# A change to a kernel

A Trainium2 kernel in raw Bass. Each change is traced through the code before it is run; then its result is given, and at the end why.

## The inputs

From the reference program:

~~~python
D_MODEL = 1024
BATCH = 1
SEQ = 1024
DEPTH = 1
N_META = 16
GRID_W = 64
BRANCH_W = D_MODEL // 2
D_MIX = 3 * BRANCH_W
NORM_EPS = 1e-6
NA_HD = 64
NA_HEADS = BRANCH_W // NA_HD
WIN_R = 8
WIN_C = 16
GLA_HEADS = 4
GLA_DV = BRANCH_W // GLA_HEADS
GLA_DK = GLA_DV // 2
GLA_KW = GLA_HEADS * GLA_DK
GLA_LR = 16
GLA_NORMALIZER = 16.0
GLA_CHUNK = 64
GLA_NORM_EPS = 1e-5
RW_N = 64
RW_HEADS = BRANCH_W // RW_N
RW_W_LORA = 64
RW_A_LORA = 64
RW_V_LORA = 32
RW_GN_EPS = 64e-5
CONV_W = 3
NA_COLS = 4 * BRANCH_W
GLA_COLS = 2 * GLA_KW + 2 * BRANCH_W + 2 * GLA_LR
RW_SHIFT_COLS = 3 * BRANCH_W + 2 * RW_W_LORA + 2 * RW_A_LORA
RW_COLS = RW_SHIFT_COLS + BRANCH_W
P_IN = NA_COLS + GLA_COLS + RW_COLS
_first_inputs = first_inputs
_narrow_inputs = first_inputs
DEPTH_2 = 2
N_MIXERS = 2
HEAD_DIM = 64
N_Q_HEADS = D_MODEL // HEAD_DIM
N_KV_HEADS = N_Q_HEADS // 4
GQA_GROUP = N_Q_HEADS // N_KV_HEADS
WINDOW = 128
BLOCK = 128
ROT_DIM = HEAD_DIM // 4
ROPE_THETA = 500000.0
def setup_inputs(seed=0):
    out = dict(first_inputs(seed))
    for name, value in second_inputs(seed + 1).items():
        if name != "x":
            out[name + "_2"] = value
    return out
def setup_inputs(seed=0):
    import zlib
    import numpy as np
    out = dict(_drawn_inputs(seed))
    spreads = {}
    factors = {'attn_sink_2': 64.0, 'lru_b_rgate_2': 55.421, 'lru_b_igate_2': 33.595}
    for name, (base, spread) in spreads.items():
        noise = np.random.default_rng([zlib.crc32(name.encode()), seed]).standard_normal(out[name].shape)
        drawn = base * np.exp(spread * noise) if base else spread * noise
        out[name] = __import__('jax').numpy.asarray(drawn.astype(out[name].dtype))
    for name, factor in factors.items():
        out[name] = (out[name] * factor).astype(out[name].dtype)
    return out
~~~

## The kernel

This version passes the check below. Parts that the changes do not touch are left out, as marked.

~~~python
from contextlib import ExitStack, contextmanager
import numpy as np
import concourse.bass as bass
from concourse import mybir
F32 = mybir.dt.float32
I32 = mybir.dt.int32
U32 = mybir.dt.uint32
ALU = mybir.AluOpType
ACT = mybir.ActivationFunctionType
AX = mybir.AxisListType
P = 128
D = 1024
KD = D // P
SEQ = 1024
META = 16
CH = 64
X0 = CH
M0 = X0 - META
COLS = X0 + SEQ
NT = SEQ // P
NC = SEQ // CH
# ... lines 22 to 37 left out
NE, FF, CAP = 16, 1024, 128
HALF_FF = FF // 2
SLABS = 24
# ... lines 41 to 43 left out
        self.sem, self.n = sem, 0
    def up(self, by=1):
        self.n += by
        return self.sem, by
    def now(self):
        return self.sem, self.n
class Core:
    def __init__(self, nc, ctx):
        self.nc, self.phases = nc, 0
        self.constants_done = Tally(ctx.enter_context(nc.semaphore("constants_done")))
        self.first_in = [Tally(ctx.enter_context(nc.semaphore(f"first_in{i}"))) for i in range(2)]
# ... lines 55 to 64 left out
        self.nc, self.ctx, self.own, self.number, self.tallies = k.nc, ctx, sb, k.phases, []
    def sb(self, name, shape, dt=F32):
        return self.own(name, shape, dt)
    def sem(self, name):
        t = Tally(self.ctx.enter_context(self.nc.semaphore(f"{name}_{self.number}")))
        self.tallies.append(t)
        return t
# ... lines 72 to 74 left out
        for first in [n for n in numbers if n - 1 not in numbers]:
# ... lines 76 to 89 left out
        st = Stage(k, sb, ctx)
        yield st
        st.restart()
def constants(k, sb):
    gp, done = k.nc.gpsimd, k.constants_done
    c = {name: sb(name, [P, P], F32) for name in ("ident", "ones", "before", "after", "upto", "from")}
    c.update((name, sb(name, [P, CH], F32)) for name in ("upto64", "from64"))
# ... lines 97 to 103 left out
        gp.affine_select(out=ap, in_=ap, compare_op=ALU.is_ge, fill=0.0, base=base, pattern=[[col, cols]],
                         channel_multiplier=part).then_inc(*done.up())
# ... lines 106 to 112 left out
    k.first = [sb(f"first_block{i}", [P, KD, P], F32) for i in range(2)]
# ... lines 114 to 136 left out
    for _ in range(n):
        pe.matmul(bank[:, 0:P], k.idle_source[:, :], k.idle_source[:, :])
NORM_SPANS = 1
def block_one_norm(k, c, ps, io, hnT, sb):
    nc = k.nc
    with stage(k, sb) as st:
# ... lines 143 to 149 left out
        squared, logged, rooted = st.sem("squared"), st.sem("logged"), st.sem("rooted")
        scaled, turned, stored = st.sem("scaled"), st.sem("turned"), st.sem("hnT_stored")
        rows = [META if t == NT else P for t in ORDER]
        col = [slice(M0, X0) if t == NT else slice(X0 + t * P, X0 + (t + 1) * P) for t in ORDER]
        src = [io["meta"] if t == NT else io["x"][0, t * P:(t + 1) * P, :] for t in ORDER]
        bank = lambda i, half: ps[2 * (i % 3) + half]
# ... lines 156 to 224 left out
    for j, (col, n) in enumerate(spans):
# ... lines 226 to 239 left out
def attention_branch(k, c, ps, io, hnT, mix, sb):
    nc = k.nc
    with stage(k, sb) as st:
        NP, RING, TILES = BW // P, 4, 16
# ... lines 244 to 252 left out
        ROWS = (((0, 4, 4), (5, 8, 4)), ((0, 0, 4), (5, 4, 7)), ((1, 0, 11),), ((1, 0, 8),))
        BIAS_ROWS, BIAS_COLS = 12, 48
        wb = k.first + [st.sb(f"w_block{i}", [P, KD, P]) for i in range(2, RING)]
# ... lines 256 to 259 left out
        gate = st.sb("na_gate", [P, NP, SEQ])
# ... lines 261 to 273 left out
        w_in = [st.sem(f"na_w_in{i}") for i in range(RING)]
        projected, copied, sig, gated = st.sem("projected"), st.sem("copied"), st.sem("gate_sigmoid"), st.sem("gated")
        vturned, vcopied = st.sem("v_turned"), st.sem("v_copied")
        scored, chain, maxed, exped, inverted, spread = (st.sem(name) for name in (
# ... lines 278 to 281 left out
        V, K, Q, G = range(4)
        first_col = (2 * BW, BW, 0, 3 * BW)
        span_of = (SPANS, SPANS, SEQ_SPANS, SEQ_SPANS)
        blocks = [(V, 0), (K, 0), (Q, 0), (G, 0), (G, 1), (G, 2)]
# ... lines 286 to 289 left out
        for b, (kind, p) in enumerate(blocks):
# ... lines 291 to 300 left out
        def spans_done(b):
            kind, p = blocks[b]
# ... lines 303 to 307 left out
        def bank(i):
            return ps[2 * (i // 2 % 3) + i % 2]
# ... lines 310 to 365 left out
        def images_ready(p, rb):
            done = [2 * (3 * len(ROWS[x]) + (x in (1, 2))) for x in range(4)]
# ... lines 368 to 563 left out
        def gate_scalar(ac, p):
            for j in range(2):
                s = at[G, p][1] + j
                ac.wait_ge(projected.sem, s + 1 - NORM_SPANS)
                ac.activation(gate[:, p, 512 * j:512 * j + 512], bank_of(s)[:, :], ACT.Sigmoid).then_inc(*sig.up())
        def fill_scalar(ac, t):
# ... lines 570 to 572 left out
            kind = V if lo < 24 else K if lo < 48 else Q
# ... lines 574 to 606 left out
        def gate_vector(ve, p):
            for j in range(2):
                s = slice(512 * j, 512 * j + 512)
                ve.wait_ge(sig.sem, 2 * p + j + 1)
                ve.tensor_tensor(gate[:, p, s], bank_of(at[G, p][1] + j)[:, :], gate[:, p, s], ALU.mult).then_inc(*gated.up())
# ... lines 612 to 628 left out
        def vector(ve):
# ... lines 630 to 638 left out
            for t in range(steps + 3):
# ... lines 640 to 651 left out
                if t < steps:
                    u = t % 3
                    p, rb, _ = item(2 * t)
# ... lines 655 to 675 left out
def keep_masks(st, gp, done):
# ... lines 677 to 679 left out
    for d, at in ((0, 0), (1, CH - 1)):
        gp.memset(keep[:, d, :].rearrange("p (c t) -> p c t", t=CH)[:, :, at:at + 1], 0.0).then_inc(*done.up())
    return keep
def chunk_sums(ve, out, x, keep, d):
    if d == 0:
        return [ve.tensor_tensor_scan(out[:, :], keep[:, 0, :], x[:, :], 0.0, ALU.mult, ALU.add)]
    back = slice(COLS - 1, X0 - 1, -1)
    return [ve.tensor_tensor_scan(out[:, 0:X0], keep[:, 0, 0:X0], x[:, 0:X0], 0.0, ALU.mult, ALU.add),
# ... lines 688 to 694 left out
    return ap.rearrange("p (c t) -> p c t", t=CH)
HANDED_OVER = 2
def gla_branch(k, c, ps, io, hnT, mix, sb):
# ... lines 698 to 703 stand in the diff
        gd, up = st.sb("gla_gd", [48, COLS]), st.sb("gla_up", [48, 2 * P])
        upb, ng, eps = st.sb("gla_up_bias", [P, 2, 2]), st.sb("gla_norm", [P, 1]), st.sb("gla_eps", [P, 1])
        V = [st.sb(f"gla_v{x}", [P, NC + 1, P]) for x in range(2)]
        swapped = [st.sb(f"gla_v_swapped{x}", [P, NC + 1, P]) for x in range(2)]
        lw, cum, tmp, qe, ke = ([st.sb(f"gla_{n}{d}", [P, COLS]) for d in range(2)]
                                for n in ("log_decay", "sums", "tmp", "qe", "ke"))
        dec = [[st.sb(f"gla_dec{x}{d}", [P, NC + 1]) for d in range(2)] for x in range(2)]
        kT, A = [st.sb(f"gla_kt{x}", [P, 2, RB, CH]) for x in range(2)], st.sb("gla_at", [P, 2, NC, CH])
        S = [st.sb(f"gla_state{d}", [P, NC + 2, P]) for d in range(2)]
        mask = st.sb("gla_mask", [P, 2, CH])
        gate, o = st.sb("gla_gate", [P, 2, SEQ]), st.sb("gla_out", [P, 2, SEQ])
        g, small_in = st.sem("gla_setup"), st.sem("gla_small_in")
        w_in, v_in = [st.sem(f"gla_w_in{i}") for i in range(3)], st.sem("gla_v_in")
        made, emptied = st.sem("made"), [st.sem(f"emptied{b}") for b in range(3)]
        lowered, logged, logsig, summed = (st.sem(n) for n in ("lowered", "logged", "log_sigmoid", "summed"))
        grown, ended = st.sem("grown"), st.sem("ended")
        scored, masked, turned, turn_copied, outer, decayed, chain = (st.sem(n) for n in (
# ... lines 721 to 726 stand in the diff
        units += [("low", 0, j, d) for j in range(3) for d in range(2)]
        units += [("v", 0, j, 0) for j in range(2, 5)] + [("k", 0, j, 0) for j in range(3)] + [("q", 0, j, 0) for j in range(2)]
# ... lines 729 to 735 stand in the diff
            if name[0] == "gd" and name[2] in k.low_banks:
# ... lines 737 to 743 stand in the diff
            if before:
                pe.wait_ge(emptied[u % 3].sem, before)
        def ready(engine, *name):
            engine.wait_ge(made.sem, number[name] + 1)
        def done(*name):
            return emptied[number[name] % 3].up()
        def emptied_by(*name):
            u = number[name]
            return emptied[u % 3].sem, sum(reads(units[x]) for x in range(u % 3, u + 1, 3))
# ... lines 753 to 756 left out
        blocks = []
        for p in range(PAIRS):
            blocks += [("k", p, base + 256 + p * P), ("q", p, base + p * P)]
        for p in range(PAIRS):
            blocks += [("gate", 2 * p + h, base + 2 * BW + p * 256 + h * P) for h in range(2)]
# ... lines 762 to 771 stand in the diff
            col = RW0 + 3 * BW + i * P
            sp.dma_start(k.first[i][:, :, :], w3[:, :, col:col + P]).then_inc(*k.first_in[i].up(16))
        def load_values(sp, p):
# ... lines 775 to 785 stand in the diff
            for d in range(2):
                sp.dma_start(up[32 * d:32 * d + 16, :], io["gla_g_up"][0][d]).then_inc(*small_in.up(16))
            sp.dma_start(upb[:, :, :], io["gla_g_b_cols"].rearrange("p (d b) -> p d b", d=2)).then_inc(*small_in.up(16))
            sp.dma_start(ng[:, :], io["gla_norm_g_cols"]).then_inc(*small_in.up(16))
            for i in range(3):
                load_block(sp, i)
            load_values(sp, 1)
# ... lines 793 to 799 stand in the diff
                sp.wait_ge(mix_out[p].sem, 64)
        def gpsimd(gp):
# ... lines 802 to 809 left out
            for p in range(PAIRS):
                for d in range(2):
# ... lines 812 to 817 stand in the diff
            for j, (col, n) in list(enumerate(SPANS))[handed:]:
                for d in range(KD):
                    x = pe.matmul(bank("gd", 0, j, 0)[0:48, 0:n], w_low[:, d, :], hnT[:, d, col:col + n], start=d == 0,
                                  stop=d == KD - 1)
                x.then_inc(*made.up(1 + handed if j == handed else 1))
        def v_tensor(pe, p, j):
            pe.wait_ge(v_in.sem, 16 * (p + 1))
            claim(pe, "v", p, j, 0)
            b = bank("v", p, j, 0)
            for i, ch in enumerate(chunks_of(j)):
                for d in range(KD):
                    for h in range(2):
                        x = pe.matmul(b[HALF[h], i * P:i * P + P], hnT[:, d, tokens(ch)], wv[:, d, h * P:h * P + P],
                                      start=d == 0, stop=d == KD - 1)
            x.then_inc(*made.up())
        def low_tensor(pe, p):
            pe.wait_ge(small_in.sem, 64)
            for j in range(3):
                pe.wait_ge(*emptied_by("gd", 0, j, 0))
            for j, (col, n) in enumerate(SPANS):
                for d in range(2):
# ... lines 839 to 851 stand in the diff
            n = len(chunks_of(j))
            if j == 0:
                for i in range(3):
                    pe.wait_ge(*emptied_by("k", p, i, 0))
                for i in range(2):
                    pe.wait_ge(*emptied_by("q", p, i, 0))
            b, t = (ps[x][:, 0:2 * n * CH].rearrange("p (d c t) -> p d c t", d=2, t=CH) for x in (3, 4))
            if j < 2 and p:
                pe.wait_ge(o_copied.sem, 4)
# ... lines 861 to 916 left out
        def tensor(pe):
# ... lines 918 to 925 left out
            for j in range(2):
                block_tensor(pe, "q", 0, j)
# ... lines 928 to 933 left out
            block_tensor(pe, "k", 1, 0)
            outer_tensor(pe, 0, 4)
            for j in range(1, 3):
                block_tensor(pe, "k", 1, j)
            for half in range(2):
                read_tensor(pe, 0, half)
# ... lines 940 to 963 stand in the diff
            next_block_tensor(pe)
        def v_scalar(ac, p, j):
            ready(ac, "v", p, j, 0)
            n = len(chunks_of(j))
            chunks, b = slice(chunks_of(j)[0], chunks_of(j)[-1] + 1), bank("v", p, j, 0)[:, 0:n * P].rearrange("p (c v) -> p c v", v=P)
            ac.activation(V[p][:, chunks, :], b, ACT.Copy)
            ac.activation(swapped[p][HALF[0], chunks, :], b[HALF[1]], ACT.Copy)
            ac.activation(swapped[p][HALF[1], chunks, :], b[HALF[0]], ACT.Copy).then_inc(*done("v", p, j, 0))
        def log_scalar(ac, p, d):
            ac.wait_ge(lowered.sem, 2 * p + d + 1)
            s = slice(M0, COLS)
            ac.activation(tmp[d][:, s], tmp[d][:, s], ACT.Exp).then_inc(*logged.up())
            ac.wait_ge(*logged.now())
            ac.activation(tmp[d][:, s], tmp[d][:, s], ACT.Ln, bias=1.0).then_inc(*logged.up())
# ... lines 978 to 988 left out
        def turn_scalar(ac, p, j):
            n = len(chunks_of(j))
            ac.wait_ge(turned.sem, 5 * p + j + 1)
            if 5 * p + j >= 2:
                ac.wait_ge(outer.sem, 2 * (5 * p + j - 1))
# ... lines 994 to 997 left out
        def square_scalar(ac, p, half):
            ac.wait_ge(read.sem, 2 * p + half + 1)
            for h in range(2):
                ac.activation(tmp[h][:, 512 * half:512 * half + 512], ps[3 + 2 * half + h][:, :], ACT.Square).then_inc(*squared.up())
        def root_scalar(ac, p):
            for j in range(2):
                for h in range(2):
                    s = slice(512 * j, 512 * j + 512)
                    ready(ac, "sum", p, j, h)
                    ac.activation(tmp[h][:, s], bank("sum", p, j, h)[:, :], ACT.Ln, bias=eps[:, 0:1],
# ... lines 1008 to 1018 stand in the diff
                ready(ac, "gd", 0, j, 0)
                ac.activation(gd[:, col:col + n], bank("gd", 0, j, 0)[0:48, 0:n], ACT.Copy).then_inc(*done("gd", 0, j, 0))
# ... lines 1021 to 1035 left out
                turn_scalar(ac, 0, j)
            for d in range(2):
                grow_scalar(ac, 1, d)
# ... lines 1039 to 1057 stand in the diff
            root_scalar(ac, 1)
        def bias_vector(ve, p):
            for j, (col, n) in enumerate(SPANS):
                for d in range(2):
                    ready(ve, "low", p, j, d)
                    ve.tensor_scalar(lw[d][:, col:col + n], bank("low", p, j, d)[:, 0:n], upb[:, d, p:p + 1], None,
                                     ALU.add).then_inc(*done("low", p, j, d))
        def lower_vector(ve, p, d):
            s = slice(M0, COLS)
            for b in range(3):
                ve.wait_ge(*emptied_by("low", p, b, d))
            ve.scalar_tensor_tensor(tmp[d][:, s], lw[d][:, s], -1.0, lw[d][:, s], ALU.mult, ALU.min).then_inc(*lowered.up())
        def sums_vector(ve, p, d):
            s = slice(M0, COLS)
            ve.wait_ge(logged.sem, 4 * p + 2 * d + 2)
            ve.scalar_tensor_tensor(lw[d][:, s], lw[d][:, s], 0.0, tmp[d][:, s], ALU.min, ALU.subtract).then_inc(*logsig.up())
# ... lines 1074 to 1077 left out
        def key_vector(ve, p, j):
            col, n = SPANS[j]
            ready(ve, "k", p, j, 0)
            for d in range(2):
                ve.wait_ge(grown.sem, 4 * p + 2 * d + 1)
                ve.tensor_tensor(ke[d][:, col:col + n], bank("k", p, j, 0)[:, 0:n], lw[d][:, col:col + n],
                                 ALU.mult).then_inc(*done("k", p, j, 0))
        def query_vector(ve, p, j):
            col, n = SEQ_SPANS[j]
            ready(ve, "q", p, j, 0)
            for d in range(2):
                ve.wait_ge(grown.sem, 4 * p + 2 * d + 2)
                ve.scalar_tensor_tensor(qe[d][:, col:col + n], bank("q", p, j, 0)[:, 0:n], CH ** -0.5, cum[d][:, col:col + n],
                                        ALU.mult, ALU.mult).then_inc(*done("q", p, j, 0))
# ... lines 1092 to 1095 left out
        def decay_vector(ve, p, j):
            n, first = len(chunks_of(j)), chunks_of(j)[0]
            for d in range(2):
                at = (1, NC)[d] if j == 0 else first + 1 - 2 * d
                ve.wait_ge(outer.sem, 2 * (5 * p + j) + d + 1)
                ve.wait_ge(ended.sem, 3 * p + 3)
# ... lines 1102 to 1115 stand in the diff
            if p and half == 0:
                ve.wait_ge(mix_out[0].sem, 64)
# ... lines 1118 to 1138 stand in the diff
            for d in range(2):
                lower_vector(ve, 0, d)
            for d in range(2):
# ... lines 1142 to 1149 left out
            for j in range(5):
                if j:
                    mask_vector(ve, 0, j)
                    decay_vector(ve, 0, j - 1)
# ... lines 1154 to 1188 stand in the diff
        gpsimd(nc.gpsimd)
        sync(nc.sync)
        tensor(nc.tensor)
        scalar(nc.scalar)
        vector(nc.vector)
def rwkv_branch(k, c, ps, io, hnT, mix, sb):
    nc = k.nc
    with stage(k, sb) as st:
        PAIRS, GROUPS, FULL = 4, 5, 4
        wb, ahead = k.first + [st.sb("w_block2", [P, KD, P])], [t.now() for t in k.first_in]
# ... lines 1199 to 1204 left out
        gate, bonus, y = full("gate", SEQ), full("bonus", SEQ), full("y", SEQ)
# ... lines 1206 to 1211 left out
        dec = [[st.sb(f"rw_dec{x}{d}", [P, NC + 1]) for d in range(2)] for x in range(2)]
        S, eps = st.sb("rw_state", [P, 2, CH]), st.sb("rw_eps", [P, 1])
# ... lines 1214 to 1219 left out
        w_in = [st.sem(f"rw_w_in{i}") for i in range(3)]
# ... lines 1221 to 1224 left out
        squared, totalled, capped, rooted, keyed, scaled_r, built = (st.sem(n) for n in (
            "squared", "totalled", "capped", "rooted", "keyed", "scaled_r", "kb_ar_built"))
        mixed_k, bonus_in, bonused, bonus_out, sig, gated = (st.sem(n) for n in (
# ... lines 1228 to 1243 left out
        class Lane:
# ... lines 1245 to 1276 left out
            def units(self):
# ... lines 1278 to 1400 left out
        def block_tensor(pe, i, banks, spans, parts=None, done=1):
            if i < 2:
                pe.wait_ge(*ahead[i])
            else:
                pe.wait_ge(w_in[i % 3].sem, 16 * (i // 3 + (i % 3 == 2)))
            for j, (col, n) in spans:
                lo, hi = parts or (0, KD)
                for d in range(lo, hi):
                    m = pe.matmul(banks[j][:, 0:n], wb[i % 3][:, d, :], hnT[:, d, col:col + n], start=d == 0,
                                  stop=d == KD - 1)
                if hi == KD:
                    m.then_inc(*projected.up(done))
# ... lines 1413 to 1632 left out
        def last_level_and_akv_tensor(pe, G):
            L, N = Lane(G - 1), Lane(G)
# ... lines 1635 to 1637 left out
            old, new = L.units(), N.units()
# ... lines 1639 to 1656 left out
        def first_level_and_uw_tensor(pe, G):
            L, N = Lane(G - 1), Lane(G)
# ... lines 1659 to 1746 left out
        def between_tensor(pe, p):
            G, old, new = GROUPS * p - 1, p > 0, p < PAIRS
# ... lines 1749 to 1930 left out
        def between_scalar(ac, p):
            G, old, new = GROUPS * p - 1, p > 0, p < PAIRS
# ... lines 1933 to 1981 left out
        def gate_scalar(ac, p, i):
            if p:
                ac.wait_ge(n_done.sem, 2 * p)
            ac.wait_ge(projected.sem, spans_done(p, 2) + i + 1)
            ac.activation(gate[:, 512 * i:512 * i + 512], Lane(GROUPS * p + 1).bank[i][:, :], ACT.Sigmoid).then_inc(*sig.up())
# ... lines 1987 to 2083 left out
        def chain_vector(ve, G, i):
            L = Lane(G)
            if L.q == 0:
                ve.wait_ge(ds_ready.sem, 2 * G + 2)
                ve.tensor_copy(S[:, :, :], L.ds[:, :, 0, :]).then_inc(*state.up())
                return
            at = (i, L.n - 1 - i)
            ve.wait_ge(stepped.sem, FULL * L.F + i + 1)
            ve.wait_ge(ds_ready.sem, 2 * G + 2)
            for d in range(2):
                ve.scalar_tensor_tensor(S[:, d, :], s_bank[:, d, :],
                                        dec[L.p % 2][d][:, L.first[d] + at[d]:L.first[d] + at[d] + 1], L.ds[:, d, at[d], :],
                                        ALU.mult, ALU.add).then_inc(*state.up())
# ... lines 2097 to 2127 left out
        def norm_vector(ve, p):
            col = lambda n: vec[n][:, p:p + 1]
            for i in range(2):
                s, tmp = slice(512 * i, 512 * i + 512), norm_tmp(p, i)
                ve.wait_ge(n_root.sem, 4 * p + 2 * i + 2)
                ve.scalar_tensor_tensor(y[:, s], y[:, s], col("ln_g"), tmp, ALU.mult, ALU.mult).then_inc(*n_chain.up())
                ve.wait_ge(*n_chain.now())
                ve.scalar_tensor_tensor(y[:, s], y[:, s], col("ln_b"), bonus[:, s], ALU.add, ALU.add).then_inc(*n_chain.up())
                ve.wait_ge(*n_chain.now())
                ve.tensor_tensor(y[:, s], y[:, s], gate[:, s], ALU.mult).then_inc(*n_done.up())
# ... lines 2138 to 2219 left out
        def gate_vector(ve, p, i):
            s = slice(512 * i, 512 * i + 512)
            ve.wait_ge(sig.sem, 2 * p + i + 1)
            ve.tensor_tensor(gate[:, s], Lane(GROUPS * p + 1).bank[i][:, :], gate[:, s], ALU.mult).then_inc(*gated.up())
# ... lines 2224 to 2281 left out
def load_out_project(sp, src, blocks, w, wt, xt, src_in, w_in, taken, beside=lambda t: None):
    wv = w.rearrange("(b p) n -> p b n", p=P)
# ... lines 2284 to 2308 left out
def block_one_out(k, ps, io, mix, X, sb):
    nc = k.nc
    with stage(k, sb) as st:
        BLOCKS, HALF_K, PAIRS = 12, 6, 4
        wt, first = st.sb("out_w", [P, BLOCKS, D]), st.sb("out_first", [P, BLOCKS, 4 * P])
# ... lines 2314 to 2320 left out
        wv = io["w_out"][0].rearrange("(b p) n -> p b n", p=P)
        w_in = [[st.sem(f"out_w_in{b}_{h}") for h in range(2)] for b in range(BLOCKS)]
# ... lines 2323 to 2325 left out
        made, joined, w_summed, x_summed = (st.sem(n) for n in (
            "products", "joined", "weights_summed", "inputs_summed"))
        squared, totalled, logged, rooted, scaled, eps_set = (st.sem(n) for n in (
            "squared", "totalled", "logged", "rooted", "scaled", "eps_set"))
# ... lines 2330 to 2353 left out
        bank = lambda p, name: ps[BANK[p][name]]
        left, right = slice(0, 512), slice(512, 1024)
        last_pair = X[:, NT - 1, left]
        ready = lambda b, h: (w_in[b][h].sem, 16)
        weight = lambda b, cols: wt[:, b, cols]
        row_cols = lambda p, r: slice(256 * (p % 3 if p < 2 else 0) + P * r, 256 * (p % 3 if p < 2 else 0) + P * r + P)
        rows_of = lambda p: third if p == 2 else first
# ... lines 2361 to 2425 left out
                pe.wait_ge(x_summed.sem, x_summed_at(p, "s3"))
# ... lines 2427 to 2442 left out
            en.wait_ge(x_summed.sem, x_summed_at(p, "s1"))
# ... lines 2444 to 2479 left out
                ve.wait_ge(joined.sem, joined_at(p, "x11"))
# ... lines 2481 to 2511 left out
                ve.wait_ge(joined.sem, joined_at(p, "x21"))
# ... lines 2513 to 2571 left out
def transpose_x(nc, c, ps, X, xT, st, x_in=None):
# ... lines 2573 to 2601 left out
def windowed_attention(k, c, ps, io, X, mix, sb):
    nc = k.nc
    with stage(k, sb) as st:
        HQ, HD, PAIRS = 16, 64, 8
        xT = st.sb("xT", [P, KD, SEQ])
        weights = st.sb("a_weights", [P, KD, D])
        flat = weights[:, :, :].rearrange("p k c -> p (k c)")
        wk = flat[:, 0:2048].rearrange("p (k c) -> p k c", k=KD)
        wv = flat[:, 2048:4096].rearrange("p (k c) -> p k c", k=KD)
# ... lines 2611 to 2613 left out
        raw, tmp = (x[:, :, :].rearrange("p k c -> p (k c)") for x in k.first)
# ... lines 2615 to 2631 left out
        sunk, scored, chain, maxed, exped, inverted, spread = (st.sem(n) for n in (
            "sink_set", "scored", "chain", "maxed", "exped", "inverted", "spread"))
        p_turned, p_copied, pv, o_taken = (st.sem(n) for n in ("p_turned", "p_copied", "pv", "o_taken"))
        out_made, out_taken, totalled, l_chain, meaned, squared, rooted, scaled, stored = (st.sem(n) for n in (
            "out_made", "out_taken", "totalled", "ln_chain", "meaned", "squared", "rooted", "scaled", "stored"))
        stored_last = st.sem("stored_last")
        made, joined, copied, w_summed, x_summed = (st.sem(n) for n in (
            "products", "joined", "first_kept", "weights_summed", "inputs_summed"))
# ... lines 2640 to 2651 left out
        bank = lambda p, name: ps[(made_at(p, name) - 1) % 4]
        first, second = slice(0, 512), slice(512, 1024)
# ... lines 2654 to 2770 left out
                pe.wait_ge(x_summed.sem, x_summed_at("t1"))
                block_product(pe, p, "s1t1", w_sum[:, 0], x_sum[0])
                turn_tensor(pe, s)
                pe.wait_ge(x_summed.sem, x_summed_at("t2"))
                block_product(pe, p, "s2t2", w_sum[:, 1], x_sum[1])
                pe.wait_ge(x_summed.sem, x_summed_at("t3"))
                pe.wait_ge(w_summed.sem, w_summed_at(p, "s3"))
                block_product(pe, p, "s3t3", w_sum[:, 2], x_sum[2])
                turn_tensor(pe, s + 1)
                pe.wait_ge(x_summed.sem, x_summed_at("t4"))
# ... lines 2781 to 2843 left out
            gp.wait_ge(w_summed.sem, w_summed_at(p, "s1"))
# ... lines 2845 to 2852 left out
        def join(ve, out, a, b, op=ALU.add):
            ve.tensor_tensor(out, a, b, op).then_inc(*joined.up())
        def join_raw(ve, s, a, b, op=ALU.add):
# ... lines 2856 to 3074 left out
def lru(k, c, ps, io, X, mix, sb):
    nc = k.nc
    with stage(k, sb) as st:
        BLK, N, PAIRS = 256, 4, 4
        xT, gT = st.sb("xT", [P, KD, SEQ]), st.sb("l_gT", [P, KD, SEQ])
        wb = k.first + [st.sb(f"w_block{i}", [P, KD, P]) for i in (2, 3)]
# ... lines 3081 to 3102 left out
        w_in, wg_in, wo_in, ln_in = [st.sem(f"l_w_in{i}") for i in range(4)], st.sem("l_wg_in"), st.sem("l_wo_in"), st.sem("ln_in")
        x_again = [st.sem(f"l_x_again{t}") for t in range(NT)]
        made, copied, joined, w_summed, x_summed = (st.sem(n) for n in (
            "products", "first_kept", "joined", "weights_summed", "inputs_summed"))
        convolved, gated_in, gates = (st.sem(n) for n in ("convolved", "gates_in", "gates"))
        scaled_in, decayed, tanhed, moved, united, rooted, first, scanned = (st.sem(n) for n in (
            "scaled_in", "decayed", "tanhed", "moved", "united", "rooted", "first", "scanned"))
# ... lines 3110 to 3113 left out
        totalled, meaned, squared, l_chain, rstd, scaled, stored = (st.sem(n) for n in (
            "totalled", "meaned", "squared", "ln_chain", "rstd", "scaled", "stored"))
# ... lines 3116 to 3128 left out
        bank = lambda use: ps[use % 8]
# ... lines 3130 to 3154 left out
        left, right = slice(0, 512), slice(512, 1024)
# ... lines 3156 to 3248 left out
                pe.wait_ge(x_summed.sem, x_summed_at("t1"))
                product(q, "s1t1", w_sum[:, 0], x_part(0))
                pe.wait_ge(x_summed.sem, x_summed_at("t2"))
                product(q, "s2t2", w_sum[:, 1], x_part(1))
                pe.wait_ge(x_summed.sem, x_summed_at("t3"))
                pe.wait_ge(w_summed.sem, w_summed_at(q, "s3"))
                product(q, "s3t3", w_sum[:, 2], x_part(2))
                pe.wait_ge(x_summed.sem, x_summed_at("t4"))
# ... lines 3257 to 3288 left out
                    pe.wait_ge(out_inputs.sem, out_inputs_at(p, "s3"))
                    pe.wait_ge(out_weights.sem, out_weights_at("t3"))
                    out_product(p, "s3t3", third_in[p], lambda j: t3_out[j])
            pe.wait_ge(out_weights.sem, out_weights_at("t4"))
# ... lines 3293 to 3303 left out
                pe.wait_ge(out_inputs.sem, out_inputs_at(p, "s1"))
# ... lines 3305 to 3487 left out
                ve.wait_ge(out_weights.sem, out_weights_at("t1"))
# ... lines 3489 to 3491 left out
                ve.wait_ge(out_weights.sem, out_weights_at("t2"))
# ... lines 3493 to 3495 left out
                ve.wait_ge(out_weights.sem, out_weights_at("t2"))
# ... lines 3497 to 3608 left out
                gp.wait_ge(w_summed.sem, w_summed_at(q, "s1"))
# ... lines 3610 to 3658 left out
def moe(k, c, ps, io, layer, X, rows, out, sb):
    nc, core = k.nc, k
    with stage(k, sb) as st:
# ... lines 3662 to 3700 left out
        SEVEN = range(FAST, NE - 1)
# ... lines 3702 to 4486 left out
def program(nc, io, out, mix, rows):
    with ExitStack() as ctx:
# ... lines 4489 to 4501 left out
        with phase(nc, k) as own:
            X = own("X", [P, NT, D], F32)
# ... lines 4504 to 4547 left out
~~~

## The check

Each version is built for the chip and then run in the instruction-level simulator with its race detector on. The run must end, and the outputs must be finite and agree with the reference within bounds. A version can fail by a data race, a semaphore race, a deadlock, NaN or inf, wrong values, a read of memory that it has not written, or a refusal by the build. The simulator fills memory that was never written with NaN and refuses most reads of bytes that still belong to an earlier tile. The race detector takes semaphore waits and drains, with what follows from them, as order. Queue order serves between TensorE's matmuls and transposes, except in the row-tile case below; on another engine it does not order a compute instruction's write after an earlier compute instruction's read, whatever the distance. It also counts as data races, when nothing orders them, two engines on one PSUM bank and 32-partition quadrant, reads included; two matmuls from different row tiles of one tiling mode into one bank and quadrant; and two Pool instructions in which different Q7 cores both read or both write the same 16 partitions, the cores being counted from each operand's start partition. A wait on an engine's compute instruction covers its earlier compute instructions. Most reads of SBUF or PSUM bytes last written under another tensor's name are refused, padding included.

## Change 1, to the kernel above

~~~diff
--- before.py
+++ after.py
@@ -698,6 +698,8 @@
     nc = k.nc
     with stage(k, sb) as st:
         PAIRS, GROUPS = 2, NC // RB
+        SEVEN = (1, 2, 6, 7, 5, 4, 3)
+        JOINED = ((0, 0), (1, 1), (1, 0), (0, 1))
         w3, base = w_blocks(io["w_in"][0]), NA_COLS
         wb = [k.first[1]] + [st.sb(f"w_block{i}", [P, KD, P]) for i in range(1, 3)]
         wv, w_low, ahead = st.sb("w_values", [P, KD, 2 * P]), low_rank(k), k.first_in[0].now()
@@ -721,6 +723,7 @@
             "scored", "masked", "turned", "turn_copied", "outer", "decayed", "chain"))
         read, o_copied, squared, rooted, sig, gated, scaled, normed = (st.sem(n) for n in (
             "read", "o_copied", "squared", "rooted", "sigmoid", "gated", "scaled", "normed"))
+        t_summed, w_summed = st.sem("t_summed"), st.sem("w_summed")
         mix_out = [st.sem(f"mix_out{p}") for p in range(PAIRS)]
         keep = keep_masks(st, nc.gpsimd, g)
         units = [("gd", 0, j, 0) for j in range(3)] + [("v", 0, j, 0) for j in range(2)]
@@ -729,7 +732,7 @@
         units += [("low", 1, j, d) for j in range(3) for d in range(2)] + [("v", 1, j, 0) for j in range(5)]
         units += [("k", 1, j, 0) for j in range(3)] + [("q", 1, j, 0) for j in range(2)]
         units += [("sum", 0, j, h) for j in range(2) for h in range(2)]
-        units += [("gate", p, j, h) for p in range(2) for h in range(2) for j in range(2)]
+        units += [("seventh", p, m, 0) for p in range(2) for m in SEVEN]
         units += [("sum", 1, j, h) for j in range(2) for h in range(2)]
         number = {name: u for u, name in enumerate(units)}
         def bank(*name):
@@ -737,7 +740,7 @@
                 return k.low_banks[name[2]]
             return ps[number[name] % 3]
         def reads(name):
-            return 2 if name[0] in "kq" else 1
+            return 2 if name[0] in ("k", "q") or name[0] == "seventh" and name[2] == 5 else 1
         def claim(pe, *name):
             u = number[name]
             before = sum(reads(units[x]) for x in range(u % 3, u, 3))
@@ -762,10 +765,34 @@
         block_of = {(kind, p): i for i, (kind, p, _) in enumerate(blocks)}
         def last_unit(i):
             kind, p, _ = blocks[i]
-            return number[("k", p, 2, 0) if kind == "k" else ("q", p, 1, 0) if kind == "q" else ("gate", p // 2, 1, p % 2)]
+            if kind == "gate":
+                return number["seventh", p // 2, (2, 4)[p % 2], 0]
+            return number[("k", p, 2, 0) if kind == "k" else ("q", p, 1, 0)]
+        def halves_of(p):
+            left, right = (wb[block_of["gate", 2 * p + h] % 3] for h in range(2))
+            return left[:, 0:4, :], left[:, 4:8, :], right[:, 0:4, :], right[:, 4:8, :]
+        a_sum = [cum[1][:, 0:512], cum[0][:, 0:512], cum[0][:, 512:1024]]
+        a_sum = {7: a_sum[0], 6: a_sum[1], 3: a_sum[2]}
+        sigma = cum[1][:, 512:1024]
+        x11, x21, x12, x22 = (hnT[:, 4 * d:4 * d + 4, X0 + 512 * j:X0 + 512 * j + 512] for j in range(2) for d in range(2))
+        def joined(p, m):
+            if m == 5.5:
+                sem, n = emptied_by("seventh", p, 5, 0)
+                return sem, n - 1
+            return emptied_by("seventh", p, m, 0)
+        def rows_of(buf):
+            return [buf[:, 512 * d:512 * d + 512] for d in range(4)]
+        t1 = [wv[:, :, :].rearrange("p k c -> p (k c)")[:, 512 * d:512 * d + 512] for d in range(4)]
+        t2 = rows_of(swapped[0][:, :, :].rearrange("p c v -> p (c v)"))
+        t3 = [lw[d // 2][:, 512 * (d % 2):512 * (d % 2) + 512] for d in range(4)]
+        t4 = rows_of(V[0][:, :, :].rearrange("p c v -> p (c v)"))
+        def pre(h, j):
+            return gate[:, h, 512 * j:512 * j + 512]
         def load_block(sp, i):
             if i >= 3:
                 sp.wait_ge(made.sem, last_unit(i - 3) + 1)
+            if i == block_of["gate", 3]:
+                sp.wait_ge(w_summed.sem, 4)
             sp.dma_start(wb[i % 3][:, :, :], w3[:, :, blocks[i][2]:blocks[i][2] + P]).then_inc(*w_in[i % 3].up(16))
         def next_block(sp, i, unit):
             sp.wait_ge(made.sem, unit + 1)
@@ -775,11 +802,12 @@
             if p:
                 sp.wait_ge(made.sem, number["v", 0, 4, 0] + 1)
             sp.dma_start(wv[:, :, :], w3[:, :, base + BW + p * 256:base + BW + p * 256 + 256]).then_inc(*v_in.up(16))
+        def outputs_of(p):
+            return JOINED if p == 0 else [(h, j) for j in range(2) for h in range(2)]
         def store(sp, p):
-            for j in range(2):
-                for h in range(2):
+            for i, (h, j) in enumerate(outputs_of(p)):
                     s = slice(512 * j, 512 * j + 512)
-                    sp.wait_ge(normed.sem, 4 * p + 2 * j + h + 1)
+                    sp.wait_ge(normed.sem, 4 * p + i + 1)
                     sp.dma_start(mix[2 * p + 4 + h][:, s], o[:, h, s]).then_inc(*mix_out[p].up(16))
         def sync(sp):
             load_values(sp, 0)
@@ -793,7 +821,8 @@
             next_block(sp, 0, number["gd", 0, 2, 0])
             for i in range(3, len(blocks)):
                 load_block(sp, i)
-            next_block(sp, 1, last_unit(max(i for i in range(len(blocks)) if i % 3 == 0)))
+            sp.wait_ge(w_summed.sem, 8)
+            next_block(sp, 1, last_unit(block_of["gate", 2]))
             for p in range(PAIRS):
                 store(sp, p)
             for p in range(PAIRS):
@@ -812,6 +841,20 @@
                     gp.wait_ge(*g.now())
                     gp.wait_ge(logged.sem, 4 * p + 2 * d + 2)
                     gp.memset(lw[d][:, 0:M0], 0.0).then_inc(*g.up())
+            gp.wait_ge(made.sem, number["v", 1, 4, 0] + 1)
+            for d in range(4):
+                gp.tensor_tensor(t1[d], x12[:, d, :], x11[:, d, :], ALU.subtract).then_inc(*t_summed.up())
+            gp.wait_ge(outer.sem, 10)
+            for d in range(4):
+                gp.wait_ge(t_summed.sem, d + 1)
+                gp.tensor_tensor(t2[d], x22[:, d, :], t1[d], ALU.subtract).then_inc(*t_summed.up())
+            gp.wait_ge(*emptied_by("k", 1, 2, 0))
+            for d in range(4):
+                gp.tensor_tensor(t3[d], x22[:, d, :], x12[:, d, :], ALU.subtract).then_inc(*t_summed.up())
+            gp.wait_ge(read.sem, 2)
+            for d in range(4):
+                gp.wait_ge(t_summed.sem, d + 5)
+                gp.tensor_tensor(t4[d], t2[d], x21[:, d, :], ALU.subtract).then_inc(*t_summed.up())
         def gd_tensor(pe):
             pe.wait_ge(*ahead)
             handed = len(k.low_banks)
@@ -839,13 +882,32 @@
                     claim(pe, "low", p, j, d)
                     pe.matmul(bank("low", p, j, d)[:, 0:n], up[32 * d:32 * d + 16, p * P:p * P + P],
                               gd[32 * d:32 * d + 16, col:col + n]).then_inc(*made.up())
-        def block_tensor(pe, kind, p, j, h=0):
-            i = block_of[kind, 2 * p + h if kind == "gate" else p]
+        def seventh_tensor(pe, p, m):
+            a11, a12, _, a22 = halves_of(p)
+            s1 = halves_of(p)[2]
+            weights = {1: a11, 2: a12, 5: s1, 4: a22}
+            moving = {1: [x11[:, d, :] for d in range(4)], 2: [x21[:, d, :] for d in range(4)],
+                      3: [x22[:, d, :] for d in range(4)], 5: t1, 6: t2, 7: t3, 4: t4}
+            if m == 1:
+                for h in range(2):
+                    i = block_of["gate", 2 * p + h]
+                    pe.wait_ge(w_in[i % 3].sem, 16 * (i // 3 + 1))
+            if m in (4, 5, 6, 7):
+                pe.wait_ge(t_summed.sem, 4 * {5: 1, 6: 2, 7: 3, 4: 4}[m])
+            if m in (7, 5, 6, 3):
+                pe.wait_ge(w_summed.sem, 4 * p + {7: 1, 5: 2, 6: 3, 3: 4}[m])
+            claim(pe, "seventh", p, m, 0)
+            for d in range(4):
+                w = weights[m][:, d, :] if m in weights else a_sum[m][:, d * P:d * P + P]
+                x = pe.matmul(bank("seventh", p, m, 0)[:, :], w, moving[m][d], start=d == 0, stop=d == 3)
+            x.then_inc(*made.up())
+        def block_tensor(pe, kind, p, j):
+            i = block_of[kind, p]
             col, n = (SPANS if kind == "k" else SEQ_SPANS)[j]
             pe.wait_ge(w_in[i % 3].sem, 16 * (i // 3 + 1))
-            claim(pe, kind, p, j, h)
+            claim(pe, kind, p, j, 0)
             for d in range(KD):
-                x = pe.matmul(bank(kind, p, j, h)[:, 0:n], wb[i % 3][:, d, :], hnT[:, d, col:col + n], start=d == 0,
+                x = pe.matmul(bank(kind, p, j, 0)[:, 0:n], wb[i % 3][:, d, :], hnT[:, d, col:col + n], start=d == 0,
                               stop=d == KD - 1)
             x.then_inc(*made.up())
         def scores_tensor(pe, p, j):
@@ -940,24 +1002,28 @@
             for j in range(2):
                 block_tensor(pe, "q", 1, j)
             sum_tensor(pe, 0)
-            block_tensor(pe, "gate", 0, 0, 0)
+            seventh_tensor(pe, 0, 1)
+            seventh_tensor(pe, 0, 2)
             scores_tensor(pe, 1, 0)
-            block_tensor(pe, "gate", 0, 1, 0)
+            seventh_tensor(pe, 0, 6)
+            seventh_tensor(pe, 0, 7)
             outer_tensor(pe, 1, 0)
             scores_tensor(pe, 1, 1)
-            block_tensor(pe, "gate", 0, 0, 1)
+            seventh_tensor(pe, 0, 5)
+            seventh_tensor(pe, 0, 4)
             outer_tensor(pe, 1, 1)
             scores_tensor(pe, 1, 2)
-            block_tensor(pe, "gate", 0, 1, 1)
+            seventh_tensor(pe, 0, 3)
+            seventh_tensor(pe, 1, 1)
             outer_tensor(pe, 1, 2)
             scores_tensor(pe, 1, 3)
-            block_tensor(pe, "gate", 1, 0, 0)
+            seventh_tensor(pe, 1, 2)
             outer_tensor(pe, 1, 3)
             scores_tensor(pe, 1, 4)
-            block_tensor(pe, "gate", 1, 1, 0)
+            seventh_tensor(pe, 1, 6)
             outer_tensor(pe, 1, 4)
-            for j in range(2):
-                block_tensor(pe, "gate", 1, j, 1)
+            for m in (7, 5, 4, 3):
+                seventh_tensor(pe, 1, m)
             for half in range(2):
                 read_tensor(pe, 1, half)
             sum_tensor(pe, 1)
@@ -1008,11 +1074,16 @@
                                   scale=1.0 / P).then_inc(*done("sum", p, j, h))
                     ac.wait_ge(*emptied_by("sum", p, j, h))
                     ac.activation(tmp[h][:, s], tmp[h][:, s], ACT.Exp, scale=-0.5).then_inc(*rooted.up())
-        def gate_scalar(ac, p, j, h):
-            ready(ac, "gate", p, j, h)
+        def keep_scalar(ac, p):
+            ready(ac, "seventh", p, 1, 0)
             if p:
                 ac.wait_ge(scaled.sem, 4)
-            ac.activation(gate[:, h, 512 * j:512 * j + 512], bank("gate", p, j, h)[:, :], ACT.Sigmoid).then_inc(*sig.up())
+            ac.activation(pre(0, 1), bank("seventh", p, 1, 0)[:, :], ACT.Copy).then_inc(*done("seventh", p, 1, 0))
+        def gate_scalar(ac, p, i):
+            ac.wait_ge(*joined(p, (2, 5.5, 4, 3)[i]))
+            if 4 * p + i:
+                ac.wait_ge(gated.sem, 4 * p + i)
+            ac.activation(sigma, pre(*JOINED[i]), ACT.Sigmoid).then_inc(*sig.up())
         def scalar(ac):
             ac.preload_act_table_set("natural_log_exp_and_others")
             for j, (col, n) in enumerate(SPANS):
@@ -1039,19 +1110,20 @@
             for half in range(2):
                 square_scalar(ac, 0, half)
             root_scalar(ac, 0)
-            gate_scalar(ac, 0, 0, 0)
+            keep_scalar(ac, 0)
             turn_scalar(ac, 1, 0)
-            gate_scalar(ac, 0, 1, 0)
+            gate_scalar(ac, 0, 0)
             turn_scalar(ac, 1, 1)
-            gate_scalar(ac, 0, 0, 1)
+            gate_scalar(ac, 0, 1)
+            gate_scalar(ac, 0, 2)
             turn_scalar(ac, 1, 2)
-            gate_scalar(ac, 0, 1, 1)
+            gate_scalar(ac, 0, 3)
+            keep_scalar(ac, 1)
             turn_scalar(ac, 1, 3)
-            gate_scalar(ac, 1, 0, 0)
+            gate_scalar(ac, 1, 0)
             turn_scalar(ac, 1, 4)
-            gate_scalar(ac, 1, 1, 0)
-            for j in range(2):
-                gate_scalar(ac, 1, j, 1)
+            for i in range(1, 4):
+                gate_scalar(ac, 1, i)
             ac.preload_act_table_set("natural_log_exp_and_others")
             for half in range(2):
                 square_scalar(ac, 1, half)
@@ -1102,14 +1174,14 @@
                 ve.tensor_tensor(S[d][:, at:at + n, :], ps[5 + d][:, 0:n * P].rearrange("p (c v) -> p c v", v=P),
                                  dec[p][d][:, first:first + n].unsqueeze(2).broadcast_to([P, n, P]),
                                  ALU.mult).then_inc(*decayed.up())
-        def chain_vector(ve, p):
-            ve.wait_ge(*decayed.now())
-            for i in range(NC - 1):
-                for d, old, new in ((0, 1 + i, 2 + i), (1, NC - i, NC - 1 - i)):
-                    if i:
-                        ve.wait_ge(chain.sem, 30 * p + 2 * i + d - 1)
-                    ve.scalar_tensor_tensor(S[d][:, new, :], S[d][:, old, :], dec[p][d][:, old:old + 1], S[d][:, new, :],
-                                            ALU.mult, ALU.add).then_inc(*chain.up())
+        def chain_vector(ve, p, i):
+            if i == 0:
+                ve.wait_ge(*decayed.now())
+            for d, old, new in ((0, 1 + i, 2 + i), (1, NC - i, NC - 1 - i)):
+                if i:
+                    ve.wait_ge(chain.sem, 30 * p + 2 * i + d - 1)
+                ve.scalar_tensor_tensor(S[d][:, new, :], S[d][:, old, :], dec[p][d][:, old:old + 1], S[d][:, new, :],
+                                        ALU.mult, ALU.add).then_inc(*chain.up())
         def out_vector(ve, p, half):
             s = slice(512 * half, 512 * half + 512)
             ve.wait_ge(read.sem, 2 * p + half + 1)
@@ -1118,21 +1190,42 @@
             for h in range(2):
                 ve.wait_ge(squared.sem, 4 * p + 2 * half + h + 1)
                 ve.tensor_copy(o[:, h, s], ps[3 + 2 * half + h][:, :]).then_inc(*o_copied.up())
-        def gate_vector(ve, p, j, h):
+        def weights_vector(ve, p):
+            a11, a12, a21, a22 = halves_of(p)
+            for h in range(2):
+                i = block_of["gate", 2 * p + h]
+                ve.wait_ge(w_in[i % 3].sem, 16 * (i // 3 + 1))
+            s7, s6, s3 = (a_sum[m].rearrange("p (d c) -> p d c", c=P) for m in (7, 6, 3))
+            if p:
+                ve.wait_ge(made.sem, number["seventh", 0, 3, 0] + 1)
+            else:
+                for j in range(2):
+                    ve.wait_ge(*emptied_by("q", 1, j, 0))
+            ve.tensor_tensor(s7, a11, a21, ALU.subtract).then_inc(*w_summed.up())
+            ve.wait_ge(*w_summed.now())
+            ve.tensor_tensor(a21, a21, a22, ALU.add).then_inc(*w_summed.up())
+            ve.wait_ge(*w_summed.now())
+            ve.tensor_tensor(s6, a21, a11, ALU.subtract).then_inc(*w_summed.up())
+            ve.wait_ge(*w_summed.now())
+            ve.tensor_tensor(s3, a12, s6, ALU.subtract).then_inc(*w_summed.up())
+        def join_vector(ve, p, m, h, j, other, op=ALU.add, behind=0):
+            ready(ve, "seventh", p, m, 0)
+            ve.wait_ge(*joined(p, behind))
+            b = bank("seventh", p, m, 0)[:, :]
+            first, second = (other, b) if op == ALU.subtract else (b, other)
+            ve.tensor_tensor(pre(h, j), first, second, op).then_inc(*done("seventh", p, m, 0))
+        def gate_vector(ve, p, i):
+            ve.wait_ge(sig.sem, 4 * p + i + 1)
+            ve.tensor_tensor(pre(*JOINED[i]), pre(*JOINED[i]), sigma, ALU.mult).then_inc(*gated.up())
+        def norm_vector(ve, p, h, j):
             s = slice(512 * j, 512 * j + 512)
-            ve.wait_ge(sig.sem, 4 * p + 2 * h + j + 1)
-            ve.tensor_tensor(gate[:, h, s], bank("gate", p, j, h)[:, :], gate[:, h, s], ALU.mult).then_inc(*done("gate", p, j, h))
-        def norm_vector(ve, p):
-            for j in range(2):
-                for h in range(2):
-                    s = slice(512 * j, 512 * j + 512)
-                    ve.wait_ge(rooted.sem, 4 * p + 2 * j + h + 1)
-                    ve.wait_ge(*emptied_by("gate", p, j, h))
-                    ve.tensor_tensor(tmp[h][:, s], tmp[h][:, s], gate[:, h, s], ALU.mult).then_inc(*scaled.up())
-                    ve.wait_ge(*scaled.now())
-                    ve.wait_ge(*o_copied.now())
-                    ve.scalar_tensor_tensor(o[:, h, s], o[:, h, s], ng[:, 0:1], tmp[h][:, s], ALU.mult,
-                                            ALU.mult).then_inc(*normed.up())
+            ve.wait_ge(rooted.sem, 4 * p + 2 * j + h + 1)
+            ve.wait_ge(gated.sem, 4 * p + JOINED.index((h, j)) + 1)
+            ve.tensor_tensor(tmp[h][:, s], tmp[h][:, s], gate[:, h, s], ALU.mult).then_inc(*scaled.up())
+            ve.wait_ge(*scaled.now())
+            ve.wait_ge(*o_copied.now())
+            ve.scalar_tensor_tensor(o[:, h, s], o[:, h, s], ng[:, 0:1], tmp[h][:, s], ALU.mult,
+                                    ALU.mult).then_inc(*normed.up())
         def vector(ve):
             ve.wait_ge(small_in.sem, 64)
             bias_vector(ve, 0)
@@ -1154,35 +1247,58 @@
                 if 2 <= j < 4:
                     sums_vector(ve, 1, j - 2)
             decay_vector(ve, 0, 4)
-            chain_vector(ve, 0)
+            for i in range(NC - 1):
+                chain_vector(ve, 0, i)
             for j in range(3):
                 key_vector(ve, 1, j)
             for half in range(2):
                 out_vector(ve, 0, half)
             for j in range(2):
                 query_vector(ve, 1, j)
-            gate_vector(ve, 0, 0, 0)
-            gate_vector(ve, 0, 1, 0)
+            weights_vector(ve, 0)
+            join_vector(ve, 0, 2, 0, 0, pre(0, 1), behind=1)
+            gate_vector(ve, 0, 0)
+            norm_vector(ve, 0, 0, 0)
+            join_vector(ve, 0, 6, 0, 1, pre(0, 1), behind=2)
             decay_vector(ve, 1, 0)
             mask_vector(ve, 1, 1)
-            gate_vector(ve, 0, 0, 1)
+            join_vector(ve, 0, 7, 1, 0, pre(0, 1), behind=6)
+            join_vector(ve, 0, 5, 1, 1, pre(1, 0), behind=7)
+            join_vector(ve, 0, 5, 0, 1, pre(0, 1), behind=6)
+            gate_vector(ve, 0, 1)
+            join_vector(ve, 0, 4, 1, 0, pre(1, 0), ALU.subtract, behind=5)
+            norm_vector(ve, 0, 1, 1)
             decay_vector(ve, 1, 1)
+            gate_vector(ve, 0, 2)
             mask_vector(ve, 1, 2)
-            gate_vector(ve, 0, 1, 1)
+            norm_vector(ve, 0, 1, 0)
+            join_vector(ve, 0, 3, 0, 1, pre(0, 1), behind=5)
+            gate_vector(ve, 0, 3)
+            norm_vector(ve, 0, 0, 1)
             decay_vector(ve, 1, 2)
             mask_vector(ve, 1, 3)
-            norm_vector(ve, 0)
-            gate_vector(ve, 1, 0, 0)
+            weights_vector(ve, 1)
+            join_vector(ve, 1, 2, 0, 0, pre(0, 1), behind=1)
+            gate_vector(ve, 1, 0)
             decay_vector(ve, 1, 3)
             mask_vector(ve, 1, 4)
-            gate_vector(ve, 1, 1, 0)
+            join_vector(ve, 1, 6, 0, 1, pre(0, 1), behind=2)
             decay_vector(ve, 1, 4)
-            chain_vector(ve, 1)
-            for j in range(2):
-                gate_vector(ve, 1, j, 1)
+            for i in range(NC - 1):
+                chain_vector(ve, 1, i)
+                if i == 8:
+                    join_vector(ve, 1, 7, 1, 0, pre(0, 1), behind=6)
+            join_vector(ve, 1, 5, 1, 1, pre(1, 0), behind=7)
+            join_vector(ve, 1, 5, 0, 1, pre(0, 1), behind=6)
+            gate_vector(ve, 1, 1)
+            join_vector(ve, 1, 4, 1, 0, pre(1, 0), ALU.subtract, behind=5)
+            gate_vector(ve, 1, 2)
+            join_vector(ve, 1, 3, 0, 1, pre(0, 1), behind=5)
+            gate_vector(ve, 1, 3)
             for half in range(2):
                 out_vector(ve, 1, half)
-            norm_vector(ve, 1)
+            for h, j in outputs_of(1):
+                norm_vector(ve, 1, h, j)
         for d in range(2):
             nc.gpsimd.memset(ke[d][:, 0:M0], 0.0).then_inc(*g.up())
         setup_done = g.n + 2 + 4
~~~

### Trace

1. Hunks, in order.
- `SEVEN`, `JOINED`: product order and output order.
- New semaphores `t_summed`, `w_summed`.
- Eight "gate" units become fourteen "seventh" units on `ps[number % 3]`; `reads` is 2 for m = 5.
- `last_unit`, `halves_of`; `a_sum` and `sigma` alias `cum`; `t1`..`t4` alias `wv`, `swapped[0]`, `lw`, `V[0]`; `load_block` gains a `w_summed` wait.
- `store` follows `outputs_of`; `next_block(sp, 1, ...)` waits `w_summed` 8.
- Pool: 16 `tensor_tensor` on `t_summed`.
- `seventh_tensor`; `block_tensor` loses `h`; new PE order.
- ScalarE: `keep_scalar`, new `gate_scalar`.
- VectorE: `chain_vector` per step, `weights_vector`, `join_vector`, `gate_vector` on `gated`, `norm_vector` per output, new order.

2. Numbering. Units: gd 0-2, v0 3-4, low0 5-10, v0 11-13, k0 14-16, q0 17-18, low1 19-24, v1 25-29, k1 30-32, q1 33-34, sum0 35-38, seventh p0 39-45, p1 46-52, sum1 53-56. Banks for m = 1,2,6,7,5,4,3: p0 0,1,2,0,1,2,0; p1 1,2,0,1,2,0,1. PE issues units in this order, so `made` matches `number`. Blocks: k0, q0, k1, q1, gates 4-7 in slots 1,2,0,1.

3. Algebra. s1 = a21+a22, s6 = s1−a11, s7 = a11−a21, s3 = a12−s6; t1 = x12−x11, t2 = x22−t1, t3 = x22−x12, t4 = t2−x21. (0,0) = P1+P2; U2 = P1+P6; U3 = U2+P7; (1,1) = U3+P5; (0,1) = U2+P5+P3; (1,0) = U3−P4. This is Winograd's form, and `first, second = (other, b)` gives U3−P4. Values are right up to fp32 rounding.

4. Weight slots. Block 6 waits `made` ≥ 35 (q1), block 7 waits `last_unit(4)+1` = 41 and `w_summed` 4; a12 is last read by product 2 and by s3, both covered. `next_block(1)` writes `k.first[1]` = `wb[0]` (block 6) after `made` ≥ 48 and `w_summed` 8, covering a11, a12 of p = 1. Slot 2 (block 5) is never reloaded. `w_in` targets: block 4 32, 5 32, 6 48, 7 48, matching the loads per slot.

5. Is `cum` free for `a_sum` and `sigma`? `weights_vector(0)` waits `emptied_by("q",1,j,0)` for j = 0, 1, which include both `query_vector` reads of `cum`. For p = 1 it waits `made` ≥ 46, past PE's last read of s3. `sigma`'s first write waits `joined(0,2)`, a VectorE instruction later than `query_vector`; later writes wait `gated` ≥ 4p+i. Other readers of `cum` (the `grow_scalar` body) are left out.

6. `t1` in `wv`: `gp.wait_ge(made.sem, number["v",1,4,0]+1)` = 30 follows the last matmul reading `wv`, and the DMA was waited by PE. `t2` in `swapped[0]` waits `outer` 10, `t4` in `V[0]` waits `read` 2; the readers are left out, though `turn_scalar` shows 2 `outer` counts per j, so 10 is all of p = 0. All Pool operands span 128 SBUF partitions, so each core keeps its 16; RAW pairs wait `t_summed` d+1 and d+5, which are the right counts.

7. Does `emptied_by("k",1,2,0)` free all of `lw` for `t3`? It is unit 32, `emptied[2]`. `key_vector(1,j)` reads `lw[d]` for j = 0,1,2 in that order; the value covers both reads of j = 2, the last, and a wait on an engine's compute instruction covers its earlier compute instructions. ScalarE's writes of `lw` were waited through `grown`. The Pool memset `lw[d][:, 0:M0]` for p = 1 precedes t3 on the same queue: is the last one, `lw[1][:, 0:48]`, ordered before `t3[2]`? The wait that would close it sits in `sums_vector`, lines 1074-1077, left out; the scan reads column 0 onward, and k1 follows it through `grown`.

8. `pre(0,1)` in p = 0. `keep_scalar` writes it; join 2 reads it after `joined(0,1)`; join 6 overwrites it after `joined(0,2)`; join 7 reads after `joined(0,6)`. Does join (5,0,1), which overwrites it with `behind=6`, follow join 7's read? The preceding join (5,1,1) waited `joined(0,7)` on the same engine, and that wait holds for everything after it. Join 4 overwrites `pre(1,0)` with `behind=5`, the full count, covering both m = 5 joins. Join 3 is covered the same way. `joined(p,5.5)` = n−1: unit 43, `emptied[1]`; earlier increments are claimed before PE writes, the next two come from VectorE in order, so n−1 is join (5,1,1).

9. Reuse of `gate` in p = 1. `keep_scalar(1)` waits `scaled` 4, all four p = 0 norms; join (1,2) waits `joined(1,1)`, so every later VectorE write inherits it. `sig` count 4p+i+1 and `gated` count agree with issue order; `gated` was declared and has no other use in the printed lines. `normed` order for p = 0 is (0,0),(1,1),(1,0),(0,1) = `JOINED`; `rooted` targets are 1, 4, 2, 3, all ≤ 4.

10. PSUM. Each seventh bank has one reader engine (ScalarE for m = 1, VectorE otherwise); `claim` waits all earlier reads, two for m = 5. No two engines meet on a bank.

11. Deadlock, first half. PE after unit 40 issues `scores(1,0)`, then product 6, needing `w_summed` 3 and `t_summed` 8: `weights_vector(0)` needs q1 emptied and blocks 4, 5 (waits `made` 19 and 33 at most); satisfied. Product 7 claims bank 0 (keep_scalar). ScalarE: keep, `turn(1,0)`, `gate(0,0)`. VectorE: join 2, `gate_vector(0,0)` needs ScalarE past `turn(1,0)`, which needs `turned` 6 from `scores(1,0)`, issued before anything waiting on that. Its `o_copied` 4 precedes. Then join 6, `decay(1,0)` needs `outer(1,0)`, after product 7, which needs unit 39 emptied, `t_summed` 12 and `w_summed` 1. Product 5 claims unit 40, product 4 unit 41, both emptied earlier; `t_summed` 16 needs `read` 2.

12. Is `mask_vector(ve,1,0)` missing? The context shows `decay_vector(1,0)` then `mask_vector(1,1)` in both versions, and the p = 0 loop has `if j: mask_vector`; chunk group 0 is unmasked.

13. Second half. `outer(1,1)` needs `turn(1,1)` and `decay(1,0)`; both come before join 7. Product 3 claims unit 42 (join 7, after `mask(1,1)`). Seventh (1,1) claims unit 43 and waits blocks 6, 7; block 7's waits are met. ScalarE `turn(1,2)` follows `gate(0,2)` (join 4, product 4 done); `outer(1,2)` follows. VectorE join 3, `gate(0,3)` after `turn(1,2)` (needs `outer` 12 and `scores(1,2)`), then `decay(1,2)`. `keep(1)` needs `scaled` 4, reached before `decay(1,2)`. Product (1,6) needs `w_summed` 7: `weights_vector(1)` follows `mask(1,3)`, which needs `scores(1,3)`, earlier on PE. `gate_vector(1,0)` needs ScalarE past `turn(1,3)`, and `gate(1,0)` there needs join (1,2) and `gated` 4, both earlier on VectorE. `outer(1,3)` precedes `decay(1,3)`; `outer(1,4)` follows product 6 and needs `turn(1,4)`, `decay(1,3)`. Products 7, 5, 4, 3 claim units 46, 47, 48, 49 (join 7 at i = 8), none behind `read_tensor(1)`. No cycle appears. The waits inside `scores`/`outer`/`read_tensor` are left out.

14. `tmp` in p = 1: `square_scalar(1)` overwrites it after `gate_scalar(1,0)` waited `joined(1,2)`, a VectorE instruction behind all four p = 0 norms, so their reads are covered. `setup_done` and `g` counts are untouched. No SBUF is added; two semaphores are. All aliases are written under their own tensors' names.

15. Weighing. No printed line shows a fault. The riskiest new access is the Pool overwrite of `lw` as `t3`, closed by `gp.wait_ge(*emptied_by("k", 1, 2, 0))`, next to `t2`/`t4`, whose readers are left out. The remaining risk is a race in those aliases; the forecast is a pass.

Verdict before the run: it passes the check (chance of passing: 72 in 100).

### Result

The version passed the check.

## Why change 1 passed

A near version failed with a data race:

~~~text
RaceCondition: Single-core race (core 0)
WRITE(gla_sums1_4) without proper synchronization with prior op READ(gla_sums1_4) which is DVE instruction #452, but this WRITE is only synchronized with DVE instructions through #444.
Prior Instruction I-5375 : DVE TensorScalarPtr wait:S[grown_4]>=8 out=[dt.float32@gla_qe1_4_set+64:[[1088, 128], [1, 512]]] in=[dt.float32@bank0_set:[[512, 128], [1, 512]], 0.125, dt.float32@gla_sums1_4_set+64:[[1088, 128], [1, 512]]] op0=AluOpType.mult reverse0=False op1=AluOpType.mult reverse1=False apply_transpose=False is_tensor_scalar_addr=False is_scalar_tensor_tensor=True is_tensor_tensor_scan=False negate_second_output=False  update:S[emptied0_4]++1
[cut]
~~~

From that version to this one:

~~~diff
--- before.py
+++ after.py
@@ -1199,4 +1199,7 @@
             if p:
                 ve.wait_ge(made.sem, number["seventh", 0, 3, 0] + 1)
+            else:
+                for j in range(2):
+                    ve.wait_ge(*emptied_by("q", 1, j, 0))
             ve.tensor_tensor(s7, a11, a21, ALU.subtract).then_inc(*w_summed.up())
             ve.wait_ge(*w_summed.now())
~~~

The change adds no SBUF; it reuses live buffers as scratch. The tightest reuse is `a_sum`, three slices of `cum`, which `weights_vector(ve, 0)` overwrites directly after `query_vector(ve, 1, j)` has read `cum[d][:, col:col + n]` on the same VectorE queue. The rule comes from the check: off TensorE, queue order does not order a compute instruction's write after an earlier compute instruction's read, whatever the distance. The added `else:` branch, `ve.wait_ge(*emptied_by("q", 1, j, 0))` for j = 0 and 1, supplies the order: units 33 and 34 each count two reads, so all four query reads are covered.

The near version lacks that branch. Its message names a write to `gla_sums1_4` (`cum[1]`) against the read I-5375: `wait:S[grown_4]>=8` is 4p+2d+2 for p = 1, d = 1, and `bank0_set` with `emptied0_4` is unit 33 (33 % 3 = 0), so j = 0, columns 64 to 575. The writer is cut from the message; it is likely `ve.tensor_tensor(s7, a11, a21, ALU.subtract)`, since s7 is `cum[1][:, 0:512]`, overlapping in columns 64 to 511. The earlier kernel had no such write, so needed no wait.

The Trainium skill, VectorE: DVE Perf Modes, measures, between two instructions on one engine, only read-after-write; harm on the chip from this write-after-read is not run.

The trace in hindsight. The forecast was right. Step 5 decided it: it named the `emptied_by("q",1,j,0)` waits as freeing `cum`, the lines the near version lacks. Step 15 ranked `t3` in `lw` as the riskiest access; the only failing run points at `cum`. Steps 5, 6, 7 and 13 rested on left-out lines (other readers of `cum`, readers of `swapped[0]` and `V[0]`, the order of the Pool memset before `t3[2]`, waits inside `scores_tensor` and `outer_tensor`); step 12 inferred the missing `mask_vector(ve,1,0)` from the pair 0 loop. The pass settles those doubts for the race detector and the simulator, not for the chip.

To carry over. When a raw Bass change reuses a live buffer as scratch, find the last readers of those columns and check that a wait or an explicit drain orders the first new write behind them (a wait on a later compute instruction of the readers' engine serves too; TensorE's matmuls and transposes among themselves apart), also where reader and writer are both on VectorE.
